# A change to a kernel

A Trainium2 kernel in Tile. Each change is traced through the code before it is run; then its result is given, and at the end why.

## The inputs

From the reference program:

~~~python
D_MODEL = 2048
BATCH = 1
SEQ = 256
DEPTH = 1
HEAD_DIM = 128
H_A = 4
H_B = 6
H_C = 6
N_HEADS = H_A + H_B + H_C
H_SOFT = H_B + H_C
MIX_WIDTH = N_HEADS * HEAD_DIM
N_BRANCH = 3
D_FF = -(-(8 * D_MODEL) // (3 * 256)) * 256
Q_BLOCK = 128
MOBA_BLOCK = 256
MOBA_TOPK = 3
MOBA_Q_CHUNK = 32
DILATIONS = ((128, 1), (512, 4), (2048, 16))
BAND_BLOCK = 128
N_BUCKETS = 32
MAX_DISTANCE = 2048
RMS_EPS = 1e-6
NEG_INF = -1e30
kernel_name = 'hybrid_sb_moba_dilated_block'
_drawn_inputs = setup_inputs
def setup_inputs(seed: int = 0) -> dict:
    key = jax.random.key(seed)
    ks = jax.random.split(key, 11)
    def nrm(k, shape, s):
        return jax.random.normal(k, shape, jnp.float32) * s
    return {
        'x': nrm(ks[0], (BATCH, SEQ, D_MODEL), 1.0),
        'g_mix': 1.0 + nrm(ks[1], (DEPTH, D_MODEL), 0.02),
        'w_in': nrm(ks[2], (DEPTH, D_MODEL, 3 * MIX_WIDTH + N_BRANCH * D_MODEL), D_MODEL ** -0.5),
        'q_gain': 1.0 + nrm(ks[3], (DEPTH, H_SOFT, HEAD_DIM), 0.02),
        'k_gain': 1.0 + nrm(ks[4], (DEPTH, H_SOFT, HEAD_DIM), 0.02),
        'w_branch': nrm(ks[5], (DEPTH, MIX_WIDTH, D_MODEL), (MIX_WIDTH / N_BRANCH) ** -0.5),
        'w_out': nrm(ks[6], (DEPTH, D_MODEL, D_MODEL), D_MODEL ** -0.5),
        'g_ffn': 1.0 + nrm(ks[7], (DEPTH, D_MODEL), 0.02),
        'w_gu': nrm(ks[8], (DEPTH, D_MODEL, 2 * D_FF), D_MODEL ** -0.5),
        'w_down': nrm(ks[9], (DEPTH, D_FF, D_MODEL), D_FF ** -0.5),
        'rel_bias': nrm(ks[10], (N_BUCKETS, H_SOFT), 0.5),
    }
def setup_inputs(seed=0):
    import zlib
    import numpy as np
    out = dict(_drawn_inputs(seed))
    spreads = {}
    factors = {'g_mix': 5.4, 'q_gain': 8.0, 'k_gain': 8.0, 'g_ffn': 4.011}
    for name, (base, spread) in spreads.items():
        noise = np.random.default_rng([zlib.crc32(name.encode()), seed]).standard_normal(out[name].shape)
        drawn = base * np.exp(spread * noise) if base else spread * noise
        out[name] = __import__('jax').numpy.asarray(drawn.astype(out[name].dtype))
    for name, factor in factors.items():
        out[name] = (out[name] * factor).astype(out[name].dtype)
    return out
~~~

## The kernel

This version passes the check below.

~~~python
from contextlib import ExitStack
import numpy as np
import concourse.bass as bass
import concourse.tile as tile
from concourse import mybir
from concourse._compat import with_exitstack
F32 = mybir.dt.float32
F32R = mybir.dt.float32r
AF = mybir.ActivationFunctionType
ALU = mybir.AluOpType
AX = mybir.AxisListType
PSUM = bass.MemoryType.PSUM
DRAM = bass.MemoryType.DRAM
P = 128
D = 2048
S = 256
NT = S // P
KT = D // P
HD = 128
H_A, H_B, H_C = 4, 6, 6
NH = H_A + H_B + H_C
H_SOFT = H_B + H_C
D_FF = 5632
NF = D_FF // P
NB = 512
EPS = 1e-6
SCALE = HD ** -0.5
N_BUCKETS = 32
MAX_DISTANCE = 2048
NEG = -1e30
NDIST = 3 * P - 1
PAR_AT = (0, KT, 2 * KT, 2 * KT + H_SOFT, 2 * KT + 2 * H_SOFT)
NPAR = PAR_AT[-1]
def distance_tables():
    d = 2 * P - 1 - np.arange(NDIST)
    exact = N_BUCKETS // 2
    df = np.maximum(d, 1).astype(np.float32)
    large = exact + (
        np.log(df / np.float32(exact)) / np.float32(np.log(MAX_DISTANCE / exact)) * np.float32(N_BUCKETS - exact)
    ).astype(np.int32)
    bucket = np.where(d < exact, np.maximum(d, 0), np.minimum(large, N_BUCKETS - 1))
    onehot = ((bucket[None, :] == np.arange(N_BUCKETS)[:, None]) & (d >= 0)[None, :]).astype(np.float32)
    count = (d <= P).astype(np.int64) + (d % 4 == 0) + (d % 16 == 0)
    causal = np.where(d >= 0, 0.0, NEG)
    dilated = np.where((d >= 0) & (count > 0), np.log(np.maximum(count, 1)), NEG)
    extra = np.concatenate([np.tile(causal, (H_B, 1)), np.tile(dilated, (H_C, 1))])
    return onehot, extra.astype(np.float32)
@with_exitstack
def hybrid_block(ctx: ExitStack, tc: tile.TileContext, x, w_in, w_branch, w_out, w_gu, w_down, rel_bias, xT, gains,
                 onehot, extra, out):
    nc = tc.nc
    x, out = x[0], out[0]
    w_in, w_branch, w_out, w_gu, w_down = (w[0] for w in (w_in, w_branch, w_out, w_gu, w_down))
    consts = ctx.enter_context(tc.tile_pool(name="consts", bufs=1))
    small = ctx.enter_context(tc.tile_pool(name="small", bufs=2))
    acc = ctx.enter_context(tc.tile_pool(name="acc", bufs=2, space=PSUM))
    tr = ctx.enter_context(tc.tile_pool(name="tr", bufs=2, space=PSUM))
    pat = ExitStack()
    att = pat.enter_context(tc.tile_pool(name="att", bufs=1, space=PSUM))
    dram = ctx.enter_context(tc.tile_pool(name="dram", bufs=1, space=DRAM))
    consts.tile([P, 344], F32, name="fill")
    par = consts.tile([P, NPAR], F32, name="par")
    nc.scalar.dma_start(par, gains)
    g1, g2, q_gain, k_gain = (par[:, a:b] for a, b in zip(PAR_AT, PAR_AT[1:]))
    ident = consts.tile([P, P], F32, name="ident")
    nc.gpsimd.memset(ident, 0.0)
    tc.keep_in_program_order(nc.gpsimd.affine_select(out=ident, in_=ident, compare_op=ALU.not_equal, fill=1.0, base=0,
                                                     pattern=[[-1, P]], channel_multiplier=1))
    def pool(stack, name, side, bufs=1):
        return stack.enter_context(tc.tile_pool(name=name, bufs=bufs, side=side, reuse_waits="tile"))
    h2_stack, ph1, pm, pgx = ExitStack(), ExitStack(), ExitStack(), ExitStack()
    LINE = 512
    pool(ctx, "rim", "right").tile([P, (LINE - 32) // 4], F32, name="rim")
    wpool = pool(ctx, "wpool", "right", 5)
    scratch = pool(ctx, "scratch", "right", 12)
    gx = pool(pgx, "gx", "right", 2)
    def half_kb(dt=F32):
        return scratch.tile([P, NB], dt, name="sc")
    turn = ["ps", "qs"]
    def banks():
        turn.reverse()
        return [acc.tile([P, NB], F32, name=turn[1]) for _ in range(2)]
    def fetch(dst, src):
        tc.keep_in_program_order(nc.sync.dma_start(dst, src))
    def split(hi, lo, src, pin=False):
        for op in nc.scalar.copy(hi, src), nc.vector.tensor_sub(lo, src, hi.bitcast(F32)):
            if pin:
                tc.keep_in_program_order(op)
    def raw_weights(w, row0, c, col0):
        raw = wpool.tile([P, 2, NB], F32, name="w_raw", bufs=4)
        src = w[row0 + c * P: row0 + (c + 2) * P, col0: col0 + NB].rearrange("(k p) n -> p k n", p=P)
        return raw, nc.sync.dma_start(raw, src)
    def weights(w, row0, k0, nk, col0):
        for c in range(k0, nk, 2):
            raw = raw_weights(w, row0, c, col0)[0]
            hi = wpool.tile([P, 2, NB], F32R, name="w_hi")
            lo = wpool.tile([P, 2, NB], F32R, name="w_lo")
            split(hi, lo, raw)
            for k in range(2):
                yield c + k, hi[:, k, :], lo[:, k, :]
    stages, slow_stages = [], []
    def advance(queue):
        while queue:
            try:
                next(queue[0])
                return
            except StopIteration:
                queue.pop(0)
    def finish_stages(queue):
        while queue:
            advance(queue)
    def project(acts, k0, w, row0, nk, col0, ps=None, done=0, last=1):
        ps = ps or banks()
        held = []
        for k, w_hi, w_lo in weights(w, row0, done, nk, col0):
            if k:
                advance(stages)
            if k % 2 == 0 and k:
                advance(slow_stages)
            held.append((k, w_hi, w_lo))
            if k < nk - last or k == nk - 1:
                for t in range(NT):
                    for kk, hi, lo in held:
                        product(ps[t], *acts.plain(t, k0 + kk), hi, lo, kk == 0, kk == nk - 1)
                held = []
        return ps
    def product(ps, ah, al, wh, wl, start=False, stop=False):
        how = dict(skip_group_check=True)
        nc.tensor.matmul(ps, ah, wh, start=start, stop=False, **how)
        nc.tensor.matmul(ps, ah, wl, start=False, stop=False, **how)
        nc.tensor.matmul(ps, al, wh, start=False, stop=stop, **how)
    def rsqrt_mean(dst, ss, n, cols):
        v = small.tile([P, cols], F32, name=f"rs_v{cols}")
        nc.vector.tensor_scalar(v, ss, 1.0 / n, EPS, op0=ALU.mult, op1=ALU.add)
        y = small.tile([P, cols], F32, name=f"rs_y{cols}")
        nc.scalar.activation(y, v, AF.Ln)
        nc.scalar.activation(y, y, AF.Exp, scale=-0.5)
        t = small.tile([P, cols], F32, name=f"rs_t{cols}")
        for it in range(2):
            nc.vector.tensor_mul(t, y, y)
            nc.vector.tensor_mul(t, t, v)
            nc.vector.tensor_scalar(t, t, -0.5, 1.5, op0=ALU.mult, op1=ALU.add)
            nc.vector.tensor_mul(dst if it else y, y, t)
    def transpose4(src):
        pt = tr.tile([P, 4, P], F32, name="tr")
        for i in range(4):
            nc.tensor.transpose(pt[:, i, :], src[:, i * P:(i + 1) * P], ident)
        return pt
    class Columns:
        def __init__(self, pl, name, nk):
            self.hi, self.lo = (pl.tile([P, nk, S], F32R, name=f"{name}_{n}") for n in ("hi", "lo"))
        def put(self, c, t, src):
            k, q = slice(4 * c, 4 * c + 4), slice(t * P, (t + 1) * P)
            split(self.hi[:, k, q], self.lo[:, k, q], src)
        def plain(self, t, k):
            return self.hi[:, k, t * P:(t + 1) * P], self.lo[:, k, t * P:(t + 1) * P]
    def sums(t0, t1, pin=False):
        a11, a12, a21, a22 = (a[:, 2 * kh:2 * kh + 2, :] for a in (t0, t1) for kh in range(2))
        first = nc.vector.tensor_sub(a22, a21, a22)
        if pin:
            tc.keep_in_program_order(first)
        nc.vector.tensor_sub(a21, a11, a21)
        nc.vector.tensor_sub(a11, a22, a11)
        nc.vector.tensor_add(a12, a12, a11)
    SUM_AT = {3: (1, 0), 5: (1, 1), 6: (0, 0), 7: (0, 1)}
    class Sums:
        def __init__(self, pl, name, wc, alloc=True):
            self.wc, self.name, self.s = wc, name, {}
            if alloc:
                for c in wc:
                    self.place(pl, c)
        def place(self, pl, c):
            self.s[c] = [pl.tile([P, 4, S], F32R, name=f"{self.name}_s{n}{c}") for n in ("hi", "lo")]
        def put_sums(self, c, t0, t1, whole=None):
            sums(t0, t1)
            if whole is not None:
                split(*self.s[c], whole)
            else:
                for t, a in enumerate((t0, t1)):
                    split(*[x[:, :, t * P:(t + 1) * P] for x in self.s[c]], a)
        def form(self, f, c, j):
            if f in SUM_AT:
                kh, t = SUM_AT[f]
                return [x[:, 2 * kh + j, t * P:(t + 1) * P] for x in self.s[c]]
            return self.plain(*{1: (0, 4 * c + j), 2: (0, 4 * c + 2 + j), 4: (1, 4 * c + 2 + j)}[f])
    class Chunks(Sums):
        def __init__(self, pl, name, n, wc, alloc=True):
            super().__init__(pl, name, wc, False)
            self.t = {}
            if alloc:
                for c in range(n):
                    self.place(pl, c)
        def place(self, pl, c):
            if c in self.wc:
                super().place(pl, c)
                self.t[c] = [[pl.tile(sh, F32R, name=f"{self.name}_{t}{n}{c}") for n in ("hi", "lo")]
                             for t, sh in enumerate(([P, 4, P], [P, 2, P]))]
            else:
                self.t[c] = [pl.tile([P, 4, S], F32R, name=f"{self.name}_{n}{c}") for n in ("hi", "lo")]
        def put(self, c, t, src, pin=False):
            if c in self.wc:
                split(*self.t[c][t], src[:, 2:4] if t else src, pin)
            else:
                split(*[x[:, :, t * P:(t + 1) * P] for x in self.t[c]], src, pin)
        def plain(self, t, k):
            c, i = k // 4, k % 4
            if c in self.wc:
                return [x[:, i - 2 if t else i] for x in self.t[c][t]]
            return [x[:, i, t * P:(t + 1) * P] for x in self.t[c]]
    class Both(Sums):
        def __init__(self, pl, cols, wc):
            super().__init__(pl, "b", wc)
            self.plain = cols.plain
    WC = (0, 1)
    def load(w, k, col0, pl=None):
        raw = pl.tile([P, 2, NB], F32, name="g_raw", bufs=6 if pl is gx else 4) if pl else wpool.tile([P, 2, NB], F32, name="w_raw", bufs=4)
        (nc.sync.dma_start if w is w_down else fetch)(raw, w[k * P:(k + 2) * P, col0:col0 + NB].rearrange("(k p) n -> p k n", p=P))
        return raw
    def parts(src):
        hi = wpool.tile([P, 2, NB], F32R, name="w_hi")
        lo = wpool.tile([P, 2, NB], F32R, name="w_lo")
        split(hi, lo, src)
        advance(stages)
        split_count[0] += 1
        if split_count[0] % 2:
            advance(slow_stages)
        for step in at_split.pop(split_count[0], ()):
            step()
        return hi, lo
    split_count = [0]
    at_split = {}
    def snapshot(ps):
        sb = half_kb()
        nc.scalar.copy(sb, ps)
        return sb
    def add_into(dsts, srcs):
        for d, a in zip(dsts, srcs):
            tc.keep_in_program_order(nc.vector.tensor_add(d, d, a))
    def quarter(acts, w, kh, col0):
        return [load(w, 4 * c + 2 * kh, col0, gx) for c in acts.wc]
    def begin_pair(acts, w, colA, colB):
        b11, b12 = (quarter(acts, w, 0, col0) for col0 in (colA, colB))
        p11 = [parts(b) for b in b11]
        u = [gx.tile([P, 2, NB], F32, name="u") for _ in acts.wc]
        for a, b, d in zip(b11, b12, u):
            nc.vector.tensor_add(d, a, b)
        b21 = quarter(acts, w, 1, colA)
        return p11, b12, u, b21, [parts(b) for b in b21]
    def project_pair(acts, w, colA, colB, begun=None, nxt=None):
        cols = (colA, colB)
        X, Y = banks()
        Z, V = others()
        def form(ps, f, srcs, start, stop, split=False):
            for i, c in enumerate(acts.wc):
                wh, wl = srcs[i] if split else parts(srcs[i])
                for j in range(2):
                    product(ps, *acts.form(f, c, j), wh[:, j], wl[:, j], start and i + j == 0,
                            stop and i + j == len(acts.wc))
        def rest(n, k, p0, p1, start=False, stop=False, raw=None):
            wh, wl = parts(raw or load(w, k, cols[n]))
            for t, ps in ((1, p1), (0, p0)):
                for j in range(2):
                    product(ps, *acts.plain(t, k + j), wh[:, j], wl[:, j], bool(start and t == 1 and j == 0), stop and j == 1)
        ks = [k for c in range(KT // 4) if c not in acts.wc for k in (4 * c, 4 * c + 2)]
        p11, b12, u, b21, p21 = begun or begin_pair(acts, w, colA, colB)
        form(X, 1, p11, True, True, True)
        s1 = snapshot(X)
        form(Y, 2, p21, True, False, True)
        form(Z, 5, u, True, True)
        z5 = snapshot(Z)
        first = [load(w, k, cols[1]) for k in ks[:2]]
        b22 = quarter(acts, w, 1, colB)
        rest(1, ks[0], Z, V, start=True, raw=first[0])
        rest(1, ks[1], Z, V, raw=first[1])
        add_into(u, b22)
        form(X, 6, u, False, True)
        x2 = snapshot(X)
        rest(1, ks[2], Z, V)
        add_into(b12, b22)
        form(X, 7, b12, False, True)
        x3 = snapshot(X)
        rest(1, ks[3], Z, V, stop=True)
        nc.vector.tensor_sub(z5, z5, x3)
        c22 = half_kb()
        nc.vector.tensor_add(c22, V, z5)
        form(Z, 3, b22, False, True)
        c12 = half_kb()
        nc.vector.tensor_sub(c12, Z, x2)
        for k in ks[:2]:
            rest(0, k, Y, X)
        add_into(u, b21)
        form(X, 4, u, False, False)
        for k in ks[2:]:
            rest(0, k, Y, X, stop=k == ks[-1])
        ahead = begin_pair(*nxt) if nxt else None
        c11 = half_kb()
        nc.vector.tensor_add(c11, Y, s1)
        return (c11, X, c12, c22), ahead
    def idle(n):
        nothing = tr.tile([P, NB], F32, name="tr")
        for _ in range(n):
            tc.keep_in_program_order(nc.tensor.matmul(nothing, zeros[:, :P], zeros, start=True, stop=True))
    x1 = dram.tile([NT, P, D], F32, name="x1")
    p1 = pool(ph1, "p1", "left")
    o_raw = p1.tile([P, NH, S], F32, name="o_raw")
    h = Columns(p1, "h", KT)
    hs = Both(p1, h, WC)
    pa = pool(pat, "pa", "left", 2)
    zeros = half_kb(F32R)
    nc.vector.memset(zeros.bitcast(F32), 0.0)
    def load_x(c, queue):
        xc = [half_kb() for _ in range(NT)]
        for t in range(NT):
            queue(xc[t], x[t * P:(t + 1) * P, c * NB:(c + 1) * NB])
        return xc
    def squares(xc, dst, c):
        for t in range(NT):
            nc.scalar.activation(half_kb(), xc[t], AF.Square, accum_out=dst[:, t, c:c + 1])
    ss1 = small.tile([P, NT, 4], F32, name="ss1", bufs=1)
    rstd = small.tile([P, NT], F32, name="rstd", bufs=1)
    gq = consts.tile([P, H_SOFT], F32, name="gq")
    V0 = 2 * NH * HD
    FIRST = 8
    raws, his, los = ([wpool.tile([P, 2, NB], dt, name=f"w_{n}", bufs=bufs) for _ in range(FIRST // 2)]
                      for n, dt, bufs in (("raw", F32, 4), ("hi", F32R, 5), ("lo", F32R, 5)))
    RAW, W_HI, W_LO = ([t[k // 2][:, k % 2] for k in range(FIRST)] for t in (raws, his, los))
    x_raw = o_raw
    def fetch_x(k, n):
        fetch(x_raw[:, k:k + n, :], xT[:, k:k + n, :])
    nc.scalar.preload_act_table_set("natural_log_exp_and_others")
    for k in range(FIRST):
        fetch_x(k, 1)
        fetch(RAW[k], w_in[k * P:(k + 1) * P, V0:V0 + NB])
    fetch_x(FIRST, 4)
    idle(7)
    def x_high(k):
        nc.scalar.activation(h.hi[:, k, :], x_raw[:, k, :], AF.Copy, scale=g1[:, k:k + 1])
    def x_low(k):
        nc.vector.scalar_tensor_tensor(h.lo[:, k, :], x_raw[:, k, :], g1[:, k:k + 1], h.hi[:, k, :].bitcast(F32),
                                       op0=ALU.mult, op1=ALU.subtract)
    ps0 = banks()
    how = dict(skip_group_check=True, stop=False)
    with tc.manual_schedule(engines={mybir.EngineType.PE, mybir.EngineType.DVE, mybir.EngineType.Activation}):
        for k in range(FIRST):
            x_high(k)
            nc.scalar.copy(W_HI[k], RAW[k])
            x_low(k)
            nc.vector.tensor_sub(W_LO[k], RAW[k], W_HI[k].bitcast(F32))
            for lo, w in ((0, W_HI), (1, W_HI), (0, W_LO)):
                for t in range(NT):
                    nc.tensor.matmul(ps0[t], h.plain(t, k)[lo], w[k], start=k + lo == 0 and w is W_HI, **how)
    def rest_of_x():
        fetch_x(FIRST + 4, 4)
        for k in range(FIRST, KT):
            x_high(k)
            x_low(k)
            yield
    def first_norm():
        rows = []
        for c in range(4):
            rows.append(load_x(c, fetch))
            yield
            if c:
                squares(rows[c - 1], ss1, c - 1)
            yield
        squares(rows[3], ss1, 3)
        yield
        sst = small.tile([P, NT], F32, name="sst", bufs=1)
        nc.vector.tensor_reduce(sst, ss1, op=ALU.add, axis=AX.X)
        rsqrt_mean(rstd, sst, D, NT)
        yield
    def sums_of_h():
        for _ in range(2):
            yield
        for c in WC:
            chunk = x_raw[:, 4 * c:4 * c + 4, :]
            tc.keep_in_program_order(nc.vector.tensor_mul(chunk, chunk, g1[:, 4 * c:4 * c + 4, None].to_broadcast([P, 4, S])))
            yield
            sums(*(chunk[:, :, t * P:(t + 1) * P] for t in range(NT)), True)
            yield
            split(*hs.s[c], chunk)
            yield
    stages.append(rest_of_x())
    slow_stages.append(sums_of_h())
    before = pa.tile([P, P], F32, name="before", bufs=1)
    nc.gpsimd.memset(before, 1.0)
    nc.gpsimd.affine_select(out=before, in_=before, compare_op=ALU.is_gt, fill=0.0, base=0,
                            pattern=[[1, P]], channel_multiplier=-1)
    neg_after = pa.tile([P, P], F32, name="neg_after", bufs=1)
    nc.gpsimd.memset(neg_after, -1.0)
    nc.gpsimd.affine_select(out=neg_after, in_=neg_after, compare_op=ALU.is_gt, fill=0.0, base=0,
                            pattern=[[-1, P]], channel_multiplier=1)
    neg_ones = pa.tile([P, P], F32, name="neg_ones", bufs=1)
    nc.gpsimd.memset(neg_ones, -1.0)
    vec = dram.tile([H_SOFT, NDIST], F32, name="vec")
    def parameters():
        nc.vector.tensor_mul(gq, q_gain, k_gain)
        nc.vector.tensor_scalar(gq, gq, SCALE, None, op0=ALU.mult)
        yield
        oh_sb, ex_sb, rb_sb = (half_kb() for _ in range(3))
        nc.gpsimd.dma_start(oh_sb[:N_BUCKETS, :NDIST], onehot)
        nc.gpsimd.dma_start(ex_sb[:H_SOFT, :NDIST], extra)
        nc.gpsimd.dma_start(rb_sb[:N_BUCKETS, :H_SOFT], rel_bias)
        yield
        yield
        pb = tr.tile([P, 4 * P], F32, name="tr")
        nc.tensor.matmul(pb[:H_SOFT, :NDIST], rb_sb[:N_BUCKETS, :H_SOFT], oh_sb[:N_BUCKETS, :NDIST], start=True, stop=True)
        nc.vector.tensor_add(ex_sb[:H_SOFT, :NDIST], ex_sb[:H_SOFT, :NDIST], pb[:H_SOFT, :NDIST])
        nc.gpsimd.dma_start(vec, ex_sb[:H_SOFT, :NDIST])
        yield
    stages.append(parameters())
    def backwards(a):
        return a[..., ::-1]
    W0, W1 = 2 * S, 2 * P
    def diag_blocks(a):
        return (a[:, 0:W0].rearrange("p (h q) -> p h q", h=2)[:, :, 0:P],
                a[:, W0:W0 + W1].rearrange("p (h q) -> p h q", h=2))
    def finish(h0, po):
        nc.scalar.copy(o_raw[:, h0:h0 + 2, :], po)
    def stick_breaking(hl, qT, kT, v):
        z = att.tile([P, 2 * NB], F32, name="att")
        for i in range(2):
            nc.tensor.matmul(z[:, i * S:(i + 1) * S], kT[:, hl + i, 0:P], qT[:, hl + i, :], start=True, stop=True)
        for i in range(2):
            nc.tensor.matmul(z[:, W0 + i * P:W0 + (i + 1) * P], kT[:, hl + i, P:S], qT[:, hl + i, P:S],
                             start=True, stop=True)
        n = W0 + W1
        l = pa.tile([P, n], F32, name="p", bufs=1)
        nc.scalar.activation(l, z[:, :n], AF.Abs)
        nc.scalar.activation(l, l, AF.Exp, scale=-1.0)
        nc.scalar.activation(l, l, AF.Ln, bias=1.0)
        sp = pa.tile([P, n], F32, name="pT", bufs=1)
        nc.vector.scalar_tensor_tensor(sp, z[:, :n], 0.0, l, op0=ALU.max, op1=ALU.add)
        lb = l
        nc.vector.scalar_tensor_tensor(lb, z[:, :n], 0.0, l, op0=ALU.min, op1=ALU.subtract)
        mask = before[:, None, :].to_broadcast([P, 2, P])
        for blk in diag_blocks(sp):
            nc.vector.tensor_mul(blk, blk, mask)
        yield
        yield
        yield
        c = att.tile([P, 2 * NB], F32, name="att")
        nc.tensor.matmul(c[:, 0:W0], neg_after, sp[:, 0:W0], start=True, stop=False)
        for i in range(2):
            nc.tensor.matmul(c[:, i * S + P:(i + 1) * S], neg_ones, sp[:, W0 + i * P:W0 + (i + 1) * P],
                             start=False, stop=i == 1)
        nc.tensor.matmul(c[:, W0:n], neg_after, sp[:, W0:n], start=True, stop=True)
        nc.vector.tensor_add(lb, lb, c[:, :n])
        nc.scalar.activation(lb, lb, AF.Exp)
        for blk in diag_blocks(lb):
            nc.vector.tensor_mul(blk, blk, mask)
        yield
        yield
        po = tr.tile([P, 2, S], F32, name="tr")
        for i in range(2):
            cols = slice((hl + i) * HD, (hl + i + 1) * HD)
            nc.tensor.matmul(po[:, i, :], v[:, 0, cols], lb[:, i * S:(i + 1) * S], start=True, stop=False)
            nc.tensor.matmul(po[:, i, P:S], v[:, 1, cols], lb[:, W0 + i * P:W0 + (i + 1) * P],
                             start=False, stop=True)
        finish(hl, po)
    def softmax_pair(h0, hl, qT, kT, v, bias):
        s = att.tile([P, 2 * NB], F32, name="att")
        for i in range(2):
            nc.tensor.matmul(s[:, i * S:(i + 1) * S], qT[:, hl + i, P:S], kT[:, hl + i, :], start=True, stop=True)
        for i in range(2):
            nc.tensor.matmul(s[:, W0 + i * P:W0 + (i + 1) * P], qT[:, hl + i, 0:P], kT[:, hl + i, 0:P],
                             start=True, stop=True)
        n = W0 + W1
        p = pa.tile([P, n], F32, name="p", bufs=1)
        nc.vector.tensor_add(p[:, 0:W0].rearrange("p (h k) -> p h k", h=2),
                             s[:, 0:W0].rearrange("p (h k) -> p h k", h=2), bias)
        nc.vector.tensor_add(p[:, W0:n].rearrange("p (h k) -> p h k", h=2),
                             s[:, W0:n].rearrange("p (h k) -> p h k", h=2), bias[:, :, P:S])
        st = pa.tile([P, 3, 4], F32, name="sm_st")
        nc.vector.tensor_reduce(st[:, 0, 0:2], p[:, 0:W0].rearrange("p (h k) -> p h k", h=2), op=ALU.max,
                                axis=AX.X, negate=True)
        nc.vector.tensor_reduce(st[:, 0, 2:4], p[:, W0:n].rearrange("p (h k) -> p h k", h=2), op=ALU.max,
                                axis=AX.X, negate=True)
        spans = [slice(0, S), slice(S, W0), slice(W0, W0 + P), slice(W0 + P, n)]
        for j, sl in enumerate(spans):
            nc.scalar.activation(p[:, sl], p[:, sl], AF.Exp, bias=st[:, 0, j:j + 1], accum_out=st[:, 1, j:j + 1])
        nc.vector.reciprocal(st[:, 2, :], st[:, 1, :])
        for j, sl in enumerate(spans):
            nc.vector.tensor_scalar(p[:, sl], p[:, sl], st[:, 2, j:j + 1], None, op0=ALU.mult)
        for _ in range(5):
            yield
        pT2 = pa.tile([P, 6 * P], F32, name="pT", bufs=1)
        pTs = [pT2[:, :3 * P], pT2[:, 3 * P:]]
        for i in range(2):
            pt = tr.tile([P, 4 * P], F32, name="tr")
            nc.tensor.transpose(pt[:, 0:P], p[:, W0 + i * P:W0 + (i + 1) * P], ident)
            nc.tensor.transpose(pt[:, P:2 * P], p[:, i * S:i * S + P], ident)
            nc.tensor.transpose(pt[:, 2 * P:3 * P], p[:, i * S + P:(i + 1) * S], ident)
            nc.scalar.copy(pTs[i].rearrange("p (b q) -> p b q", b=3),
                           backwards(pt[:, :3 * P].rearrange("p (b q) -> p b q", b=3)))
            yield
        yield
        po = tr.tile([P, 2, S], F32, name="tr")
        for i in range(2):
            cols = slice((hl + i) * HD, (hl + i + 1) * HD)
            nc.tensor.matmul(po[:, i, :], v[:, 0, cols], pTs[i][:, 0:S], start=True, stop=False)
            nc.tensor.matmul(po[:, i, P:S], v[:, 1, cols], pTs[i][:, S:3 * P], start=False, stop=True)
        finish(h0, po)
    def rows_to_columns(g, sbs, dst):
        if g:
            ss = pa.tile([P, 4 * NT * 2], F32, name="ss", bufs=1)
            for i, sb in enumerate(sbs):
                junk = half_kb()
                for hd in range(4):
                    cols = slice(hd * HD, (hd + 1) * HD)
                    nc.scalar.activation(junk[:, cols], sb[:, cols], AF.Square,
                                         accum_out=ss[:, 4 * i + hd:4 * i + hd + 1])
                yield
            rr = pa.tile([P, 4 * NT * 2], F32, name="rr", bufs=1)
            rsqrt_mean(rr, ss, HD, 4 * NT * 2)
            yield
        for i, sb in enumerate(sbs):
            if g:
                sb3 = sb.rearrange("p (h d) -> p h d", h=4)
                nc.vector.tensor_mul(sb3, sb3, rr[:, 4 * i:4 * i + 4, None].to_broadcast([P, 4, HD]))
            yield
            j, t = divmod(i, NT)
            pt = transpose4(sb)
            d = dst[j][:, :, t * P:(t + 1) * P]
            if j:
                nc.scalar.copy(d, pt)
            elif g:
                hs = 4 * g - H_A
                nc.vector.tensor_mul(d, backwards(pt), gq[:, hs:hs + 4, None].to_broadcast([P, 4, P]))
            else:
                nc.scalar.activation(d, pt, AF.Copy, scale=SCALE)
        yield
    def attention(g, qT, kT, v):
        biases = []
        if g:
            for hl in (0, 2):
                bias = pa.tile([P, 2, S], F32, name="bias")
                nc.gpsimd.dma_start(bias, bass.AP(tensor=vec.tensor, offset=vec.offset + (4 * g - H_A + hl) * NDIST,
                                                  ap=[[1, P], [NDIST, 2], [1, S]]))
                biases.append(bias)
        for hl in (0, 2):
            if g:
                yield from softmax_pair(4 * g + hl, hl, qT, kT, v, biases[hl // 2])
            else:
                yield from stick_breaking(hl, qT, kT, v)
            yield
    gate_mem = dram.tile([3, 4, NT, P, NB], F32, name="gate_mem")
    def keep_gate(c, b, srcs):
        for t in range(NT):
            gt = half_kb()
            nc.scalar.activation(gt, srcs[t], AF.Sigmoid, scale=rstd[:, t:t + 1])
            nc.gpsimd.dma_start(gate_mem[b, c, t], gt)
    heads = {}
    def keep_v(g, ps):
        if g:
            finish_stages(slow_stages)
        heads["v", g] = v = pa.tile([P, NT, NB], F32, name="v", bufs=1)
        def scaled():
            for t in range(NT):
                nc.scalar.activation(v[:, t, :], ps[t], AF.Copy, scale=rstd[:, t:t + 1])
            yield
        if g:
            finish_stages([scaled()])
            slow_stages.append(attention(g, *heads["qk", g], v))
        else:
            stages.extend((first_norm(), scaled()))
    def keep_qk(g, q0, q1, k0, k1):
        sbs = []
        for t, (src, own) in enumerate(((q0, True), (q1, False), (k0, True), (k1, True))):
            sb = src if own else half_kb()
            nc.scalar.activation(sb, src, AF.Copy, scale=rstd[:, t % NT:t % NT + 1])
            sbs.append(sb)
        heads["qk", g] = qkT = [pa.tile([P, 4, S], F32, name=f"{n}T") for n in "qk"]
        if g:
            stages.append(rows_to_columns(g, sbs, qkT))
        else:
            slow_stages.append(rows_to_columns(g, sbs, qkT))
            slow_stages.append(attention(g, *qkT, heads["v", g]))
    chunks = [(c, b) for c in range(4) for b in range(3)]
    units = [("v", 0), ("gate", chunks[0]), ("qk", 0), ("qk", 1), ("v", 1), ("qk", 2), ("v", 2), ("qk", 3), ("v", 3)]
    units += [("gate", chunks[1])] + [("gates", chunks[i:i + 2]) for i in range(2, len(chunks), 2)]
    def gate_col(c, b):
        return 3 * NH * HD + b * D + c * NB
    def pair_of(kind, what):
        if kind == "qk":
            return hs, w_in, what * NB, NH * HD + what * NB
        if kind == "gates":
            return hs, w_in, gate_col(*what[0]), gate_col(*what[1])
    def in_turn():
        turn.reverse()
        return [acc.tile([P, NB], F32, name=turn[1]) for _ in range(2)]
    def beside():
        return [acc2.tile([P, NB], F32, name=n) for n in "zv"]
    def split_o(k):
        split(o.hi[:, k:k + 4, :], o.lo[:, k:k + 4, :], o_raw[:, k:k + 4, :], True)
    others = in_turn
    ahead = None
    for (kind, what), after in zip(units, units[1:] + [(None, None)]):
        if kind == "gates" and what[0] == chunks[4]:
            finish_stages(slow_stages)
            pat.close()
            acc2 = ctx.enter_context(tc.tile_pool(name="acc2", bufs=1, space=PSUM))
            others = beside
            o = Columns(pool(ph1, "o", "left"), "o", NH)
            for i in range(NH // 4):
                at_split[split_count[0] + 22 * i + 14] = [lambda k=4 * i: split_o(k)]
        nxt = pair_of(*after)
        if kind in ("qk", "gates"):
            ps, ahead = project_pair(*pair_of(kind, what), ahead, nxt)
            if others is in_turn:
                turn.reverse()
        else:
            ps = project(h, 0, w_in, 0, KT, V0 + what * NB if kind == "v" else gate_col(*what),
                         *((ps0, FIRST) if (kind, what) == ("v", 0) else ()))
            ahead = begin_pair(*nxt) if nxt else None
        finish_stages(stages)
        if kind == "v":
            keep_v(what, ps)
        elif kind == "qk":
            keep_qk(what, *ps)
        elif kind == "gate":
            keep_gate(*what, ps)
        else:
            keep_gate(*what[0], ps[:2])
            keep_gate(*what[1], ps[2:])
    pgx.close()
    tc.keep_in_program_order(nc.scalar.preload_act_table_set("natural_log_exp_and_others"))
    m = Columns(pool(pm, "pm", "right"), "m", KT)
    def to_m(c, srcs):
        for t in range(NT):
            m.put(c, t, transpose4(srcs[t]))
            yield
    for c in range(4):
        ms = [half_kb() for _ in range(NT)]
        for b, (k0, nk) in enumerate(((0, H_A), (H_A, H_B), (H_A + H_B, H_C))):
            gt = [half_kb() for _ in range(NT)]
            for t in range(NT):
                nc.gpsimd.dma_start(gt[t], gate_mem[b, c, t])
            ps = project(o, k0, w_branch, k0 * P, nk, c * NB)
            for t in range(NT):
                if b == 0:
                    nc.vector.tensor_mul(ms[t], ps[t], gt[t])
                else:
                    nc.vector.tensor_mul(gt[t], ps[t], gt[t])
                    nc.vector.tensor_add(ms[t], ms[t], gt[t])
        stages.append(to_m(c, ms))
    finish_stages(stages)
    ph1.close()
    pe = pool(ctx, "pe", "left")
    h2 = Chunks(pool(h2_stack, "h2p", "left"), "h", KT // 4, WC)
    def next_h(c, xc):
        hs = []
        for t in range(NT):
            pt = transpose4(xc[t])
            hs.append(half_kb().rearrange("p (k q) -> p k q", k=4))
            nc.vector.tensor_mul(hs[t], pt, g2[:, 4 * c:4 * c + 4, None].to_broadcast([P, 4, P]))
            h2.put(c, t, hs[t])
            yield
        if c in WC:
            h2.put_sums(c, *hs)
            yield
    ss2 = small.tile([P, NT, 4], F32, name="ss2", bufs=1)
    def keep_x1(c, ps, xc):
        for t in range(NT):
            nc.vector.tensor_add(xc[t], ps[t], xc[t])
            nc.gpsimd.dma_start(x1[t, :, c * NB:(c + 1) * NB], xc[t])
        squares(xc, ss2, c)
        stages.append(next_h(c, xc))
    gx = pool(h2_stack, "gx2", "left", 2)
    for c in range(4):
        xc = load_x(c, nc.gpsimd.dma_start)
        ps = project(m, 0, w_out, 0, KT, c * NB)
        if c == 3:
            ahead = begin_pair(h2, w_gu, 0, D_FF)
        keep_x1(c, ps, xc)
    pm.close()
    pr = pool(ctx, "pr", "right")
    gd = pool(ctx, "gd", "right", 4)
    rstd2 = small.tile([P, NT], F32, name="rstd2", bufs=1)
    def second_norm():
        sst2 = small.tile([P, NT], F32, name="sst2", bufs=1)
        nc.vector.tensor_reduce(sst2, ss2, op=ALU.add, axis=AX.X)
        rsqrt_mean(rstd2, sst2, D, NT)
        for _ in range(8):
            yield
        tc.keep_in_program_order(nc.scalar.preload_act_table_set("silu_and_others"))
        yield
    stages.append(second_norm())
    WD = (4, 6, 8)
    ORDER = [0, 1, 2, 4, 3, 6, 5, 8, 7, 9, 10]
    EARLY = 3
    a = Chunks(None, "a", NF // 4, WD, False)
    a_mem = dram.tile([NF // 4, P, 4, S], F32, name="a_mem")
    def to_a(c, srcs):
        for t in range(NT):
            pt = transpose4(srcs[t])
            if c < EARLY:
                a.put(c, t, pt)
            else:
                st = half_kb().rearrange("p (k q) -> p k q", k=4)
                nc.scalar.copy(st, pt)
                nc.gpsimd.dma_start(a_mem[c, :, :, t * P:(t + 1) * P], st)
            yield
    for c in ORDER[:EARLY]:
        a.place(pe, c)
    for c in range(D_FF // NB):
        nxt = (h2, w_gu, (c + 1) * NB, D_FF + (c + 1) * NB) if c + 1 < D_FF // NB else None
        (g0, g1_, u0, u1), ahead = project_pair(h2, w_gu, c * NB, D_FF + c * NB, ahead, nxt)
        sg = [half_kb() for _ in range(NT)]
        for t, (g, u) in enumerate(((g0, u0), (g1_, u1))):
            nc.scalar.activation(sg[t], g, AF.Silu, scale=rstd2[:, t:t + 1])
            nc.vector.scalar_tensor_tensor(sg[t], u, rstd2[:, t:t + 1], sg[t], op0=ALU.mult, op1=ALU.mult)
        stages.append(to_a(c, sg))
    def take_a(pl, c):
        a.place(pl, c)
        raw = pr.tile([P, 4, S], F32, name="a_raw", bufs=2)
        nc.gpsimd.dma_start(raw, a_mem[c])
        if c in WD:
            t0, t1 = (raw[:, :, t * P:(t + 1) * P] for t in range(NT))
            a.put(c, 0, t0)
            a.put(c, 1, t1)
            a.put_sums(c, t0, t1, raw)
        else:
            split(*a.t[c], raw)
    h2_stack.close()
    pd = pool(ctx, "pd", "left")
    def take_rest():
        for c in ORDER[EARLY:]:
            take_a(pd, c)
            yield
            yield
    stages.append(take_rest())
    def down_pair(c0, mine, spare, queues):
        own = dict(zip(((0, 0), (1, 0), (0, 1), (1, 1)), mine()))
        begun = set()
        xc = {}
        for t in range(NT):
            for n in range(2):
                xc[t, n] = half_kb()
                nc.gpsimd.dma_start(xc[t, n], x1[t, :, c0 + n * NB:c0 + (n + 1) * NB])
        def into(ps, lhs, wh, wl, last=False):
            for j in range(2):
                product(ps, *lhs(j), wh[:, j], wl[:, j], id(ps) not in begun, last and j == 1)
                begun.add(id(ps))
        def rest(c, n, kh, last=False):
            k = 4 * c + 2 * kh
            wh, wl = parts(load(w_down, k, c0 + n * NB))
            for t in range(NT):
                into(own[t, n], lambda j: a.plain(t, k + j), wh, wl, last)
        def form(ps, f, c, src, last=False):
            wh, wl = parts(src)
            into(ps, lambda j: a.form(f, c, j), wh, wl, last)
        def seven(c, f1, f5, f6, f7, last):
            def quarter(kh, n):
                return load(w_down, 4 * c + 2 * kh, c0 + n * NB, gd)
            b11 = quarter(0, 0)
            form(f1, 1, c, b11, last)
            yield
            b12 = quarter(0, 1)
            u = gd.tile([P, 2, NB], F32, name="u", bufs=1)
            tc.keep_in_program_order(nc.vector.tensor_add(u, b11, b12))
            form(f5, 5, c, u, last)
            yield
            b22 = quarter(1, 1)
            nc.vector.tensor_add(u, u, b22)
            form(f6, 6, c, u, last)
            yield
            nc.vector.tensor_add(b12, b12, b22)
            form(f7, 7, c, b12, last)
            yield
            form(own[0, 1], 3, c, b22)
            yield
            b21 = quarter(1, 0)
            form(own[0, 0], 2, c, b21)
            yield
            nc.vector.tensor_add(u, u, b21)
            form(own[1, 0], 4, c, u)
            yield
        def combine(f1, f5, f6, f7):
            s1 = snapshot(f1)
            nc.vector.tensor_add(xc[0, 0], xc[0, 0], s1)
            nc.vector.tensor_add(s1, f6, s1)
            s3 = half_kb()
            nc.vector.tensor_add(s3, f7, s1)
            s5 = snapshot(f5)
            yield
            nc.vector.tensor_add(xc[1, 0], xc[1, 0], s3)
            nc.vector.tensor_sub(s1, s5, s1)
            nc.vector.tensor_add(xc[0, 1], xc[0, 1], s1)
            nc.vector.tensor_sub(s3, s5, s3)
            nc.vector.tensor_add(xc[1, 1], xc[1, 1], s3)
            yield
        def by_sevens():
            f = spare()
            for c in WD:
                yield from seven(c, *f, c == WD[-1])
            yield from combine(*f)
        sevens = by_sevens()
        plain = [(c, n, kh) for c in ORDER if c not in WD for kh in range(2) for n in range(2)]
        for i, at in enumerate(plain[:-4]):
            rest(*at)
            if i >= 6:
                next(sevens, None)
        for _ in sevens:
            pass
        for n in range(2):
            for kh in range(2):
                rest(plain[-1][0], n, kh, kh == 1)
            for t in range(NT):
                for half in range(2):
                    n0 = half * (NB // 2)
                    cols = slice(n0, n0 + NB // 2)
                    y = xc[t, n]
                    nc.vector.tensor_add(y[:, cols], own[t, n][:, cols], y[:, cols])
                    queues[half].dma_start(
                        out[t * P:(t + 1) * P, c0 + n * NB + n0:c0 + n * NB + n0 + NB // 2], y[:, cols])
    def in_acc():
        return banks() + banks()
    def elsewhere():
        return [acc2.tile([P, NB], F32, name=n) for n in "zv"] + [tr.tile([P, NB], F32, name="tr") for _ in range(2)]
    down_pair(0, in_acc, elsewhere, (nc.scalar, nc.gpsimd))
    down_pair(2 * NB, elsewhere, in_acc, (nc.scalar, nc.sync))
_INS = ["x", "w_in", "w_branch", "w_out", "w_gu", "w_down", "rel_bias"]
def kernel(**inputs):
    import concourse.bacc as bacc
    from concourse.bass_utils import run_bass_kernel_spmd
    nc = bacc.Bacc("TRN2", target_bir_lowering=False, num_devices=1, dynamic_dma_scratch_size=4096)
    given = {name: np.ascontiguousarray(inputs[name]) for name in _INS}
    given["xT"] = np.ascontiguousarray(inputs["x"][0].reshape(S, KT, P).transpose(2, 1, 0))
    given["gains"] = np.ascontiguousarray(np.concatenate(
        [np.reshape(inputs[name], (-1, P)) for name in ("g_mix", "g_ffn", "q_gain", "k_gain")]).T)
    given["onehot"], given["extra"] = distance_tables()
    arrays, args = {}, []
    for name, a in given.items():
        arrays[f"in_{name}"] = a
        args.append(nc.dram_tensor(f"in_{name}", a.shape, mybir.dt.from_np(a.dtype), kind="ExternalInput").ap())
    args.append(nc.dram_tensor("out_0", (1, S, D), F32, kind="ExternalOutput").ap())
    with tile.TileContext(nc, schedule_with_timeline_sim=True) as tc:
        hybrid_block(tc, *args)
    r = run_bass_kernel_spmd(nc, [arrays], core_ids=[0])
    return r.results[0]["out_0"]
~~~

## The check

Each version is built for the chip and then run in the instruction-level simulator with its race detector on. The run must end, and the outputs must be finite and agree with the reference within bounds. A version can fail by a data race, a semaphore race, a deadlock, NaN or inf, wrong values, a read of memory that it has not written, or a refusal by the build. The simulator fills memory that was never written with NaN and refuses most reads of bytes that still belong to an earlier tile. Tile gives a tile its slot at its first write; tiles of one tag take their slots in the order in which the code first writes them, while other ready work may be reordered; a deadlock over slots is found when the kernel is built. The race detector takes semaphore waits and drains, with what follows from them, as order. Queue order serves between TensorE's matmuls and transposes, except in the row-tile case below; on another engine it does not order a compute instruction's write after an earlier compute instruction's read, whatever the distance. It also counts as data races, when nothing orders them, two engines on one PSUM bank and 32-partition quadrant, reads included; two matmuls from different row tiles of one tiling mode into one bank and quadrant; and two Pool instructions in which different Q7 cores both read or both write the same 16 partitions, the cores being counted from each operand's start partition. A wait on an engine's compute instruction covers its earlier compute instructions. Most reads of SBUF or PSUM bytes last written under another tensor's name are refused, padding included.

## Change 1, to the kernel above

~~~diff
--- before.py
+++ after.py
@@ -6,6 +6,7 @@
 from concourse._compat import with_exitstack
 F32 = mybir.dt.float32
 F32R = mybir.dt.float32r
+U16 = mybir.dt.uint16
 AF = mybir.ActivationFunctionType
 ALU = mybir.AluOpType
 AX = mybir.AxisListType
@@ -90,12 +91,21 @@
         raw = wpool.tile([P, 2, NB], F32, name="w_raw", bufs=4)
         src = w[row0 + c * P: row0 + (c + 2) * P, col0: col0 + NB].rearrange("(k p) n -> p k n", p=P)
         return raw, nc.sync.dma_start(raw, src)
+    split_count = [0]
+    at_split = {}
+    def after_split():
+        split_count[0] += 1
+        for step in at_split.pop(split_count[0], ()):
+            step()
+    def behind(n, step, *args):
+        at_split.setdefault(n, []).append(lambda: step(*args))
     def weights(w, row0, k0, nk, col0):
         for c in range(k0, nk, 2):
             raw = raw_weights(w, row0, c, col0)[0]
             hi = wpool.tile([P, 2, NB], F32R, name="w_hi")
             lo = wpool.tile([P, 2, NB], F32R, name="w_lo")
             split(hi, lo, raw)
+            after_split()
             for k in range(2):
                 yield c + k, hi[:, k, :], lo[:, k, :]
     stages, slow_stages = [], []
@@ -149,9 +159,9 @@
     class Columns:
         def __init__(self, pl, name, nk):
             self.hi, self.lo = (pl.tile([P, nk, S], F32R, name=f"{name}_{n}") for n in ("hi", "lo"))
-        def put(self, c, t, src):
+        def put(self, c, t, src, pin=False):
             k, q = slice(4 * c, 4 * c + 4), slice(t * P, (t + 1) * P)
-            split(self.hi[:, k, q], self.lo[:, k, q], src)
+            split(self.hi[:, k, q], self.lo[:, k, q], src, pin)
         def plain(self, t, k):
             return self.hi[:, k, t * P:(t + 1) * P], self.lo[:, k, t * P:(t + 1) * P]
     def sums(t0, t1, pin=False):
@@ -221,14 +231,12 @@
         lo = wpool.tile([P, 2, NB], F32R, name="w_lo")
         split(hi, lo, src)
         advance(stages)
-        split_count[0] += 1
-        if split_count[0] % 2:
+        in_pairs[0] += 1
+        if in_pairs[0] % 2:
             advance(slow_stages)
-        for step in at_split.pop(split_count[0], ()):
-            step()
+        after_split()
         return hi, lo
-    split_count = [0]
-    at_split = {}
+    in_pairs = [0]
     def snapshot(ps):
         sb = half_kb()
         nc.scalar.copy(sb, ps)
@@ -603,7 +611,7 @@
             others = beside
             o = Columns(pool(ph1, "o", "left"), "o", NH)
             for i in range(NH // 4):
-                at_split[split_count[0] + 22 * i + 14] = [lambda k=4 * i: split_o(k)]
+                at_split[split_count[0] + 22 * i + 12] = [lambda k=4 * i: split_o(k)]
         nxt = pair_of(*after)
         if kind in ("qk", "gates"):
             ps, ahead = project_pair(*pair_of(kind, what), ahead, nxt)
@@ -623,13 +631,26 @@
         else:
             keep_gate(*what[0], ps[:2])
             keep_gate(*what[1], ps[2:])
+    def turn_out(src, room):
+        halves = scratch.tile([P, 2, NB], U16, name="sc")
+        tc.keep_in_program_order(nc.scalar.copy(halves, src.bitcast(U16).rearrange("p (n b) -> p b n", b=2)))
+        turned = room[:, :NB].bitcast(U16).rearrange("p (k q) -> p k q", k=8)
+        tc.keep_in_program_order(nc.scalar.dma_start_transpose(turned, halves.rearrange("p b n -> p (b n)")))
+    def turn_in(room):
+        words = room[:, NB:]
+        turned = room[:, :NB].bitcast(U16).rearrange("p (b k q) -> p b k q", b=2, k=4)
+        tc.keep_in_program_order(nc.scalar.copy(words.bitcast(U16).rearrange("p (k q b) -> p b k q", b=2, k=4), turned))
+        return words.rearrange("p (k q) -> p k q", k=4)
     pgx.close()
     tc.keep_in_program_order(nc.scalar.preload_act_table_set("natural_log_exp_and_others"))
     m = Columns(pool(pm, "pm", "right"), "m", KT)
     def to_m(c, srcs):
+        n = split_count[0]
         for t in range(NT):
-            m.put(c, t, transpose4(srcs[t]))
-            yield
+            k = 4 * (2 * (c % 2) + t)
+            room = o_raw[:, k:k + 4, :].rearrange("p k q -> p (k q)")
+            behind(n + (4, 5)[t], turn_out, srcs[t], room)
+            behind(n + (7, 8)[t], lambda t, room: m.put(c, t, turn_in(room), True), t, room)
     for c in range(4):
         ms = [half_kb() for _ in range(NT)]
         for b, (k0, nk) in enumerate(((0, H_A), (H_A, H_B), (H_A + H_B, H_C))):
@@ -643,33 +664,41 @@
                 else:
                     nc.vector.tensor_mul(gt[t], ps[t], gt[t])
                     nc.vector.tensor_add(ms[t], ms[t], gt[t])
-        stages.append(to_m(c, ms))
-    finish_stages(stages)
-    ph1.close()
-    pe = pool(ctx, "pe", "left")
-    h2 = Chunks(pool(h2_stack, "h2p", "left"), "h", KT // 4, WC)
+        to_m(c, ms)
+    def into_h(c, t, room):
+        words = turn_in(room)
+        nc.vector.tensor_mul(words, words, g2[:, 4 * c:4 * c + 4, None].to_broadcast([P, 4, P]))
+        h2.put(c, t, words)
     def next_h(c, xc):
-        hs = []
+        n = split_count[0]
+        rooms = [part.rearrange("p k q -> p (k q)").bitcast(F32) for part in a.t[ORDER[c % EARLY]]]
+        out_at, in_at = ((4, 5), (7, 8)) if c < 3 else ((1, 2), (7, 8))
         for t in range(NT):
-            pt = transpose4(xc[t])
-            hs.append(half_kb().rearrange("p (k q) -> p k q", k=4))
-            nc.vector.tensor_mul(hs[t], pt, g2[:, 4 * c:4 * c + 4, None].to_broadcast([P, 4, P]))
-            h2.put(c, t, hs[t])
-            yield
+            behind(n + out_at[t], turn_out, xc[t], rooms[t])
+            behind(n + in_at[t], into_h, c, t, rooms[t])
         if c in WC:
-            h2.put_sums(c, *hs)
-            yield
+            behind(n + in_at[1] + 1, lambda: h2.put_sums(c, *[r[:, NB:].rearrange("p (k q) -> p k q", k=4) for r in rooms]))
     ss2 = small.tile([P, NT, 4], F32, name="ss2", bufs=1)
     def keep_x1(c, ps, xc):
         for t in range(NT):
             nc.vector.tensor_add(xc[t], ps[t], xc[t])
             nc.gpsimd.dma_start(x1[t, :, c * NB:(c + 1) * NB], xc[t])
         squares(xc, ss2, c)
-        stages.append(next_h(c, xc))
-    gx = pool(h2_stack, "gx2", "left", 2)
+        next_h(c, xc)
     for c in range(4):
         xc = load_x(c, nc.gpsimd.dma_start)
         ps = project(m, 0, w_out, 0, KT, c * NB)
+        if c == 0:
+            ph1.close()
+            pe = pool(ctx, "pe", "left")
+            WD = (4, 6, 8)
+            ORDER = [0, 1, 2, 4, 3, 6, 5, 8, 7, 9, 10]
+            EARLY, LATE = 3, 9
+            a = Chunks(None, "a", NF // 4, WD, False)
+            for e in ORDER[:EARLY]:
+                a.place(pe, e)
+            h2 = Chunks(pool(h2_stack, "h2p", "left"), "h", KT // 4, WC)
+            gx = pool(h2_stack, "gx2", "left", 2)
         if c == 3:
             ahead = begin_pair(h2, w_gu, 0, D_FF)
         keep_x1(c, ps, xc)
@@ -686,23 +715,26 @@
         tc.keep_in_program_order(nc.scalar.preload_act_table_set("silu_and_others"))
         yield
     stages.append(second_norm())
-    WD = (4, 6, 8)
-    ORDER = [0, 1, 2, 4, 3, 6, 5, 8, 7, 9, 10]
-    EARLY = 3
-    a = Chunks(None, "a", NF // 4, WD, False)
     a_mem = dram.tile([NF // 4, P, 4, S], F32, name="a_mem")
-    def to_a(c, srcs):
+    PAIR = 22
+    def room_of_a():
+        return pr.tile([P, 4, S], F32, name="a_raw", bufs=2).rearrange("p k q -> p (k q)")
+    def out_of_rows(src, rooms):
+        rooms.append(room_of_a())
+        turn_out(src, rooms[-1])
+    def into_a(c, t, rooms):
+        words = turn_in(rooms[t])
+        if c < EARLY:
+            behind(split_count[0] + (7, 10)[t], a.put, c, t, words, True)
+        elif c < LATE:
+            nc.gpsimd.dma_start(a_mem[c, :, :, t * P:(t + 1) * P], words)
+        else:
+            a.put(c, t, words, True)
+    def to_a(c, srcs, out_at, in_at):
+        n, rooms = split_count[0], []
         for t in range(NT):
-            pt = transpose4(srcs[t])
-            if c < EARLY:
-                a.put(c, t, pt)
-            else:
-                st = half_kb().rearrange("p (k q) -> p k q", k=4)
-                nc.scalar.copy(st, pt)
-                nc.gpsimd.dma_start(a_mem[c, :, :, t * P:(t + 1) * P], st)
-            yield
-    for c in ORDER[:EARLY]:
-        a.place(pe, c)
+            behind(n + out_at[t], out_of_rows, srcs[t], rooms)
+            behind(n + in_at[t], into_a, c, t, rooms)
     for c in range(D_FF // NB):
         nxt = (h2, w_gu, (c + 1) * NB, D_FF + (c + 1) * NB) if c + 1 < D_FF // NB else None
         (g0, g1_, u0, u1), ahead = project_pair(h2, w_gu, c * NB, D_FF + c * NB, ahead, nxt)
@@ -710,7 +742,10 @@
         for t, (g, u) in enumerate(((g0, u0), (g1_, u1))):
             nc.scalar.activation(sg[t], g, AF.Silu, scale=rstd2[:, t:t + 1])
             nc.vector.scalar_tensor_tensor(sg[t], u, rstd2[:, t:t + 1], sg[t], op0=ALU.mult, op1=ALU.mult)
-        stages.append(to_a(c, sg))
+        if c + 1 < D_FF // NB:
+            to_a(c, sg, (14, 18), (PAIR + 3, PAIR + 7))
+        else:
+            to_a(c, sg, (2, 4), (8, 10))
     def take_a(pl, c):
         a.place(pl, c)
         raw = pr.tile([P, 4, S], F32, name="a_raw", bufs=2)
@@ -724,8 +759,11 @@
             split(*a.t[c], raw)
     h2_stack.close()
     pd = pool(ctx, "pd", "left")
+    for c in ORDER:
+        if c >= LATE:
+            a.place(pd, c)
     def take_rest():
-        for c in ORDER[EARLY:]:
+        for c in ORDER[EARLY:-2]:
             take_a(pd, c)
             yield
             yield
~~~

### Trace

1. Hunks in order.
- `U16` is added; `split_count`/`at_split` move up with `after_split`, `behind`; `weights` now counts its splits.
- `Columns.put` gains `pin`; `parts` uses `in_pairs` for `slow_stages`.
- `split_o` offset changes from 14 to 12.
- `turn_out`/`turn_in` are new: "sc" tiles, ACT copies, a DMA transpose on the ACT queue into a room.
- `to_m` uses four rooms in `o_raw`, delays (4,5) and (7,8).
- `next_h` uses rooms in the early `a` tiles, with the same delays; for c=3 the out delays are (1,2). `ph1.close()` and the `pe`, `h2p`, `gx2` allocations move behind the first `w_out` projection.
- `to_a` uses rooms of tag "a_raw" (bufs=2), delays (14,18),(25,29), and (2,4),(8,10) for the last chunk.
- Chunks 9 and 10 of `a` are placed in `pd` directly; `take_rest` covers `ORDER[3:-2]` = 4,3,6,5,8,7.

2. Is the transposed layout right? `halves[p,b,n]` is half b of word n. As `[128,1024]` its column is b·512+n. Transposed by 128-column blocks, `turned[p,k8,q]` is column k8·128+p of row q, with k8 = 4b+k. `turn_in` reads it as `(b k q)` and writes `(k q b)`, so word (k,q) is `src[q,128k+p]`. A uint16 value is exact in fp32. The tile is 2·512·2 = 2048 bytes, the size of the other "sc" tiles. The layout is right.

3. Is the transpose legal? The Trainium skill's DMA page asks for an HWDGE issuer, SBUF destination, 2-byte elements and partitions in multiples of 16. It also warns that transposes of two streams in flight corrupt each other. All of these are issued by `nc.scalar`, so there is one stream, and 128 partitions of uint16 fit.

4. Does `split_o` still finish before the rooms overwrite `o_raw`? A full `project_pair` with a successor makes 2+2+2+1+2+1+2+2+2+2 = 18 splits, plus 4 from `begin_pair`. From `chunks[4]` on, four pairs give 22·3+18 = 84. The steps fall at 12, 34, 56, 78, all inside. The branch projections make 2+3+3 = 8 splits per chunk, and the first `turn_out` is 12 splits after the gates. That ordering holds.

5. Are all of m's parts written before `w_out` reads them? `to_m(3)` sets n; `project(m, ...)` for c=0 makes splits n+1 to n+8, and the pair k=12,13 belongs to n+7. `behind(n + (7, 8)[t], ...)` puts m(3,0) at n+7, m(3,1) at n+8. After n+7 `weights` yields 12; with `last=1`, `k < nk - last` is 12 < 15, so products are issued for both t at once. `m.plain(1,12)` and `plain(1,13)` are read before `m.put(3,1)` has been traced. Those bytes hold what the closed `gx` left, or nothing. This is a read of unwritten or foreign data if the program reaches the simulator.

6. Same question for h2 chunk 3. `next_h(3)` runs after `begin_pair`. The following splits are: form 5 at n+1,n+2; `rest` of k=8,10 at n+3,n+4; form 6 at n+5,n+6; `rest(1, ks[2])`, k=12, at n+7. That `rest` reads t=1 first, and `into_h(3,1)` is at n+8. The same kind of early read occurs again.

7. Do "sc" slots suffice in the branch loop? At split 4 of the next chunk two old `ms`, two new `ms`, a few `gt` and one `halves` are live, below 12. Nothing sticks there.

8. "a_raw" rooms in a steady trip. With n for chunk c, the rooms open at n+14 and n+18 and are read by `turn_in` at n+25 and n+29; for c<3 the puts are at n+32 and n+39. The next chunk has n+22, so it opens rooms at n+36 and n+40. Each opening is later than the release of its predecessor: 36 after 32, 40 after 39. Two slots suffice.

9. The last trip. Let n9 be the count at `to_a(9)`. `project_pair` for c=10 has `nxt` None and `ahead = begin_pair(*nxt) if nxt else None` adds nothing, so it makes only 18 splits, with n10 = n9+18. Chunk 9 opens rooms at n9+14 and n9+18. Its `turn_in` steps are at n9+25 and n9+29, which is n10+7 and n10+11. Chunk 10 uses `(2, 4)`: rooms at n10+2 and n10+4. So a further "a_raw" tile is first written at n10+2 while both slots belong to chunk 9, whose readers come at n10+7 and n10+11.

10. Could another order rescue this? The first write of the new room is `tc.keep_in_program_order(nc.scalar.dma_start_transpose(...))` on Activation. The release of chunk 9's first room needs `tc.keep_in_program_order(nc.scalar.copy(words...))`, on Activation, and the pinned `a.put(..., True)`, whose `nc.scalar.copy` is also on Activation and whose `nc.vector.tensor_sub` is not; all are later in the code. The transpose waits for the slot, the slot waits for the copy, and the copy is kept behind the transpose. The tag's other users make it tighter: `take_rest` runs by `advance(stages)` from the first `parts` of `down_pair`, and its "a_raw" tile for chunk 4 precedes the room of n10+2 in the same tag. It too waits for a chunk 9 room. The cycle holds on every schedule that respects the pins.

11. Are chunks 9 and 10 otherwise ready in time? `ORDER` puts them last among the plain chunks, long after n10+11, so no early read arises there.

12. Weighing: the slot cycle of steps 9 and 10 is found when the kernel is built. The early reads of steps 5 and 6 are also certain in program order but need the simulator to show them, so they come second. The forecast is a deadlock over the two "a_raw" slots at the end of the gate-up phase. What remains uncertain is whether the pins bind an ACT-issued DMA against an ACT copy; were they looser, the unwritten read of m chunk 3 would be met first.

Verdict before the run: it deadlocks (chance of passing: 4 in 100).

### Result

The version deadlocked.

~~~text
DeadlockException: Deadlock detected!
Tile g_raw_10511 (needed by I-10512, InstDMACopy from kernel.py::227) is waiting for a slot of tag 'g_raw' (without tag= or offset=, a tile's tag is its name) of pool 'gd' (bufs=4); all of that tag's slots are held by g_raw_10269, g_raw_10320, g_raw_10364, g_raw_10452.
Tile a_raw_10092 (needed by I-10093, InstDMACopy from kernel.py::752) is waiting for a slot of tag 'a_raw' (without tag= or offset=, a tile's tag is its name) of pool 'pr' (bufs=2); all of that tag's slots are held by a_raw_10035, a_raw_9973.
Tile w_raw_10464 (needed by I-10465, InstDMACopy from kernel.py::227) is waiting for a slot of tag 'w_raw' (without tag= or offset=, a tile's tag is its name) of pool 'wpool' (bufs=4); all of that tag's slots are held by w_raw_10337, w_raw_10377, w_raw_10406, w_raw_10434.
If the tiles on a line above must be live at the same time, raise bufs= for their tag or give some of them another tag.
  line 876, in kernel: with tile.TileContext(nc, schedule_with_timeline_sim=True) as tc:
~~~

## Trying a fix

Steps 9 and 10 found this: a_raw_10092, line 752, is likely chunk 4's tile in `take_a`; a_raw_9973 and a_raw_10035 are likely chunk 9's rooms. The g_raw and w_raw waits likely follow. Steps 5 and 6 hold too, so both early reads are mended.

~~~diff
--- before.py
+++ after.py
@@ -651,5 +651,5 @@
             room = o_raw[:, k:k + 4, :].rearrange("p k q -> p (k q)")
             behind(n + (4, 5)[t], turn_out, srcs[t], room)
-            behind(n + (7, 8)[t], lambda t, room: m.put(c, t, turn_in(room), True), t, room)
+            behind(n + (6, 7)[t], lambda t, room: m.put(c, t, turn_in(room), True), t, room)
     for c in range(4):
         ms = [half_kb() for _ in range(NT)]
@@ -673,5 +673,5 @@
         n = split_count[0]
         rooms = [part.rearrange("p k q -> p (k q)").bitcast(F32) for part in a.t[ORDER[c % EARLY]]]
-        out_at, in_at = ((4, 5), (7, 8)) if c < 3 else ((1, 2), (7, 8))
+        out_at, in_at = ((4, 5), (7, 8)) if c < 3 else ((1, 2), (6, 7))
         for t in range(NT):
             behind(n + out_at[t], turn_out, xc[t], rooms[t])
@@ -743,8 +743,10 @@
             nc.scalar.activation(sg[t], g, AF.Silu, scale=rstd2[:, t:t + 1])
             nc.vector.scalar_tensor_tensor(sg[t], u, rstd2[:, t:t + 1], sg[t], op0=ALU.mult, op1=ALU.mult)
-        if c + 1 < D_FF // NB:
+        if c < LATE:
             to_a(c, sg, (14, 18), (PAIR + 3, PAIR + 7))
+        elif c == LATE:
+            to_a(c, sg, (8, 12), (PAIR - 3, PAIR - 2))
         else:
-            to_a(c, sg, (2, 4), (8, 10))
+            to_a(c, sg, (14, 16), (22, 24))
     def take_a(pl, c):
         a.place(pl, c)
@@ -764,4 +766,6 @@
             a.place(pd, c)
     def take_rest():
+        for _ in range(2):
+            yield
         for c in ORDER[EARLY:-2]:
             take_a(pd, c)
~~~

Chunk 9 opens rooms at n9+8 and n9+12, after chunk 8's reads, and empties them at n10+1 and n10+2. `take_rest` then allocates at n10+3 to n10+13, and chunk 10 at n10+14 and n10+16, so two slots suffice. Chunk 4 is first read at n10+8, chunk 10 after n10+49. The m and h2 writes now precede their reads at split 7. A race or slot wait around the new transposes, hidden until now, is the main remaining risk. Chance of passing: 77 in 100.

The patched version was refused by the build.

~~~text
DOES NOT COMPILE: [INTERNAL_ERROR] [NCC_INLA001] Unhandled exception with message: === BIR verification failed ===
Reason: Instruction output is consumed by FP32r matmult I-10089 but is not rounded to FP32r
Instruction: I-5748
Opcode: DmaTransposeAnt
Instruction Source: (DmaTransposeAnt: I-5748)Source Kernel "kernel:"File "kernel.py",line 638
Output index: 0
Argument AP:
Access Pattern: [[2048,128],[128,8],[1,128]]
Offset: 0
Memory Location: {a_hi0_5644}@SB<0,7168>(128x4096)#Internal DebugInfo: <a_hi0_5644||[128, 4, 256]>
[cut]
~~~

### A second try, on top of the first

The run shows the slot deadlock gone: scheduling finished, and a second fault that it hid now shows. The build refuses DmaTransposeAnt I-5748, issued in `turn_out`, line 638, because its output a_hi0_5644 is also read by FP32r matmult I-10089 and is not rounded. `next_h` takes its rooms from `a.t[ORDER[c % EARLY]]`, which are F32R tiles bitcast to F32; the change set this off. The words that `turn_in` leaves there are unrounded too, in chunks 0, 1 and 2 of a. The rooms of `to_m` and `to_a` are plain F32. A repair can use F32 tiles of 4096 bytes per partition that no FP32r matmul reads. Chunks 0 to 2 can take six g_raw slots, free until `begin_pair`; chunk 3 comes after it and can take both a_raw slots, free until the first `to_a`.

~~~diff
--- before.py
+++ after.py
@@ -672,9 +672,13 @@
     def next_h(c, xc):
         n = split_count[0]
-        rooms = [part.rearrange("p k q -> p (k q)").bitcast(F32) for part in a.t[ORDER[c % EARLY]]]
+        rooms = []
+        def open_room(t):
+            rooms.append(room_of_a() if c == 3 else
+                         gx.tile([P, 2, NB], F32, name="g_raw", bufs=6).rearrange("p k n -> p (k n)"))
+            turn_out(xc[t], rooms[t])
         out_at, in_at = ((4, 5), (7, 8)) if c < 3 else ((1, 2), (6, 7))
         for t in range(NT):
-            behind(n + out_at[t], turn_out, xc[t], rooms[t])
-            behind(n + in_at[t], into_h, c, t, rooms[t])
+            behind(n + out_at[t], open_room, t)
+            behind(n + in_at[t], lambda t: into_h(c, t, rooms[t]), t)
         if c in WC:
             behind(n + in_at[1] + 1, lambda: h2.put_sums(c, *[r[:, NB:].rearrange("p (k q) -> p k q", k=4) for r in rooms]))
~~~

No transpose or `turn_in` now writes an F32R tile, so the rounding refusal should go. No space is added. Rooms of chunks 0 to 2 are last read by split 9 after their count, before the six g_raw loads of `begin_pair`; chunk 3's a_raw rooms end at split 7, and chunk 0 of a opens its own at 14 after a later count. Another build rule on the transposes or a race could still be hidden, since the simulator has not yet run. Chance of passing: 77 in 100.

The patched version passed the check.

The run confirms that both faults are cured for the check; the patched version was not run on a chip. No run tested the earlier reads for m and h2 chunk 3 alone, so those two edits are not proven necessary. The patch keeps every DMA transpose. It gives up the rooms inside a's early tiles, starts `take_rest` two splits later, opens and reads chunk 9's rooms earlier and turns chunk 10 later.

## Why change 1 failed

Tiles of one tag are first written in code order, and here chunk 9's pinned reads on Activation were kept behind the tag's next writers, so a writer must not wait for a slot that only a reader kept behind it frees. Before the change only `take_a` used "a_raw", and no room stood in its way.

The second rule is the build's: it refuses an unrounded write whose output it takes an FP32r matmul to consume. The zeros that `nc.vector.memset(zeros.bitcast(F32), 0.0)` writes pass it. Formerly only `split` wrote a's tiles, through F32R outputs. By the code, `a.put` still rewrites all the bytes of chunks 0 to 2 through those outputs before `down_pair` reads them. So the refusal does not show that a matmul would have read unrounded values, and for this fault the second try meets a rule of the build.

On a chip. The build stops while the instructions are being ordered, so no program exists and nothing reaches a chip.

The trace in hindsight. The forecast of a deadlock was right. Steps 9 and 10 decided it and hold: the 18-split last pair, the reads at n10+7 and n10+11, and the order on Activation. The result fits pins that bind an ACT-issued DMA against an ACT copy, which step 12 left open.

Steps 5 and 6 agree with a recount, but no run reached those early reads: the patched version moves chunk 3's last writes to split 7, ahead of the products. Step 7 closed on an uncounted "a few `gt`". Step 3 checked the transpose's own rules and left out who else reads its destination; the bitcast of a's F32R tiles in `next_h` was the second fault.

To carry over. When steps are delayed by a split count and pinned on one engine, recount the last trip, where the successor's splits are missing. Check there that no pinned writer needing a slot precedes the pinned reader that frees it, counting the tag's other users too. Before borrowing a tile as scratch, check whether an FP32r matmul reads it.
